# Gate tiles fetched back in sets of four through a re-laid DRAM scratch, with the gate and GELU buffers moved to match

A Trainium2 kernel in raw Bass, reviewed for correctness before it was run.

## The reference

~~~python
import jax, jax.numpy as jnp
from jax import lax
import numpy as np
D_MODEL = 1024
BATCH = 1
SEQ = 512
DEPTH = 1
CHUNK = 64
EPS = 1e-6
D_MIX = D_MODEL
ATT_HEADS = 8
ATT_KV_HEADS = 2
ATT_HEAD_DIM = 64
ATT_REP = ATT_HEADS // ATT_KV_HEADS
WINDOW = 128
WIN_CHUNKS = WINDOW // CHUNK
ATT_WIDTH = ATT_HEADS * ATT_HEAD_DIM
KV_WIDTH = ATT_KV_HEADS * ATT_HEAD_DIM
SGU_WIDTH = D_MIX - ATT_WIDTH
SGU_GROUPS = 4
SGU_GROUP_DIM = SGU_WIDTH // SGU_GROUPS
SGU_LEN = 128
IN_WIDTH = ATT_WIDTH + 2 * KV_WIDTH + 2 * SGU_WIDTH
PEER_HEADS = 8
N_KEYS = 128
N_EXPERTS = N_KEYS * N_KEYS
PEER_TOPK = 16
D_KEY = 256
D_HALF = D_KEY // 2
PEER_TOKEN_BLOCK = 128
kernel_name = "hybrid_swa_sink_gmlp_peer_block"
def _rms_norm(x, g):
    x32 = x.astype(jnp.float32)
    y = x32 * lax.rsqrt(jnp.mean(x32 * x32, axis=-1, keepdims=True) + EPS)
    return y.astype(x.dtype) * g
def _layer_norm(x, g):
    x32 = x.astype(jnp.float32)
    mu = jnp.mean(x32, axis=-1, keepdims=True)
    var = jnp.mean(jnp.square(x32 - mu), axis=-1, keepdims=True)
    return ((x32 - mu) * lax.rsqrt(var + EPS)).astype(x.dtype) * g
def _modulate(h, shift, scale):
    return h * (1 + scale[:, None, :]) + shift[:, None, :]
def _window_sink_attention(q, k, v, sinks):
    B, S = q.shape[:2]
    nc = S // CHUNK
    pad = WIN_CHUNKS - 1
    qc = q.reshape(B, nc, CHUNK, ATT_KV_HEADS, ATT_REP, ATT_HEAD_DIM)
    def band(t):
        t = t.reshape(B, nc, CHUNK, ATT_KV_HEADS, ATT_HEAD_DIM)
        t = jnp.pad(t, ((0, 0), (pad, 0), (0, 0), (0, 0), (0, 0)))
        return jnp.concatenate([t[:, i:i + nc] for i in range(WIN_CHUNKS)], axis=2)
    kb, vb = band(k), band(v)
    scores = jnp.einsum('bnqgrd,bnkgd->bngrqk', qc, kb).astype(jnp.float32) * (ATT_HEAD_DIM ** -0.5)
    key_chunk = jnp.arange(nc)[:, None] - pad + jnp.arange(WIN_CHUNKS * CHUNK)[None, :] // CHUNK
    valid = (key_chunk >= 0)[None, :, None, None, None, :]
    scores = jnp.where(valid, scores, jnp.finfo(jnp.float32).min)
    sink = jnp.broadcast_to(sinks.astype(jnp.float32).reshape(1, 1, ATT_KV_HEADS, ATT_REP, 1, 1),
                            scores.shape[:-1] + (1,))
    probs = jax.nn.softmax(jnp.concatenate([scores, sink], axis=-1), axis=-1)[..., :-1]
    out = jnp.einsum('bngrqk,bnkgd->bnqgrd', probs.astype(v.dtype), vb)
    return out.reshape(B, S, ATT_WIDTH)
def _spatial_gating(u, v, w_s, b_s, g_norm):
    B, S = u.shape[:2]
    nb = S // SGU_LEN
    vn = _layer_norm(v, g_norm).reshape(B, nb, SGU_LEN, SGU_GROUPS, SGU_GROUP_DIM)
    pos_chunk = jnp.arange(SGU_LEN) // CHUNK
    mask = pos_chunk[None, :] <= pos_chunk[:, None]
    w = jnp.where(mask[None], w_s, 0)
    mixed = jnp.einsum('gij,bnjgc->bnigc', w, vn) + b_s.T[None, None, :, :, None]
    return u * mixed.reshape(B, S, SGU_WIDTH)
def _peer(h, w_query, sub_keys, expert_down, expert_up):
    B, S, D = h.shape
    T = B * S
    xt = h.reshape(T, D)
    q = (xt @ w_query).reshape(T, PEER_HEADS, 2, D_HALF)
    s = jnp.einsum('thpd,hpnd->thpn', q, sub_keys).astype(jnp.float32)
    top_s, top_i = lax.top_k(s, PEER_TOPK)
    cand = (top_s[:, :, 0, :, None] + top_s[:, :, 1, None, :]).reshape(T, PEER_HEADS, PEER_TOPK * PEER_TOPK)
    best_s, best_c = lax.top_k(cand, PEER_TOPK)
    i1 = jnp.take_along_axis(top_i[:, :, 0], best_c // PEER_TOPK, axis=-1)
    i2 = jnp.take_along_axis(top_i[:, :, 1], best_c % PEER_TOPK, axis=-1)
    ids = (i1 * N_KEYS + i2).reshape(T, PEER_HEADS * PEER_TOPK)
    gates = jax.nn.softmax(best_s, axis=-1).reshape(T, PEER_HEADS * PEER_TOPK).astype(h.dtype)
    nb = T // PEER_TOKEN_BLOCK
    def block(args):
        xb, idb, gb = args
        a = jnp.einsum('tkd,td->tk', expert_down[idb], xb)
        act = jax.nn.gelu(a.astype(jnp.float32), approximate=False).astype(xb.dtype) * gb
        return jnp.einsum('tk,tkd->td', act, expert_up[idb])
    y = lax.map(block, (xt.reshape(nb, PEER_TOKEN_BLOCK, D),
                        ids.reshape(nb, PEER_TOKEN_BLOCK, -1),
                        gates.reshape(nb, PEER_TOKEN_BLOCK, -1)))
    return y.reshape(B, S, D)
def setup_inputs(seed: int = 0) -> dict:
    key = jax.random.key(seed)
    ks = jax.random.split(key, 20)
    D = D_MODEL
    nrm = lambda k, shape, s: jax.random.normal(k, shape, jnp.float32) * s
    gain = lambda k: 1.0 + nrm(k, (DEPTH, D), 0.05)
    return {
        "x": nrm(ks[0], (BATCH, SEQ, D), 1.0),
        "c": nrm(ks[1], (BATCH, D), 1.0),
        "w_ada": nrm(ks[2], (DEPTH, D, 6 * D), 0.5 * D ** -0.5),
        "b_ada": nrm(ks[3], (DEPTH, 6 * D), 0.01),
        "g_pre_mix": gain(ks[4]),
        "g_post_mix": gain(ks[5]),
        "g_pre_ffn": gain(ks[6]),
        "g_post_ffn": gain(ks[7]),
        "w_in": nrm(ks[8], (DEPTH, D, IN_WIDTH), D ** -0.5),
        "attn_sinks": nrm(ks[9], (DEPTH, ATT_HEADS), 1.0),
        "sgu_norm": 1.0 + nrm(ks[10], (DEPTH, SGU_WIDTH), 0.05),
        "sgu_w": nrm(ks[11], (DEPTH, SGU_GROUPS, SGU_LEN, SGU_LEN), SGU_LEN ** -0.5),
        "sgu_b": 1.0 + nrm(ks[12], (DEPTH, SGU_GROUPS, SGU_LEN), 0.1),
        "w_out": nrm(ks[13], (DEPTH, D_MIX, D), D_MIX ** -0.5),
        "peer_query": nrm(ks[14], (DEPTH, D, PEER_HEADS * D_KEY), D ** -0.5),
        "peer_keys": nrm(ks[15], (DEPTH, PEER_HEADS, 2, N_KEYS, D_HALF), D_HALF ** -0.5),
        "peer_down": nrm(ks[16], (DEPTH, N_EXPERTS, D), D ** -0.5),
        "peer_up": nrm(ks[17], (DEPTH, N_EXPERTS, D), D ** -0.5),
    }
def reference(x, c, w_ada, b_ada, g_pre_mix, g_post_mix, g_pre_ffn, g_post_ffn, w_in, attn_sinks,
              sgu_norm, sgu_w, sgu_b, w_out, peer_query, peer_keys, peer_down, peer_up):
    c_act = jax.nn.silu(c)
    o1 = ATT_WIDTH
    o2 = o1 + KV_WIDTH
    o3 = o2 + KV_WIDTH
    o4 = o3 + SGU_WIDTH
    for l in range(DEPTH):
        mod = c_act @ w_ada[l] + b_ada[l]
        sh1, sc1, gt1, sh2, sc2, gt2 = jnp.split(mod, 6, axis=-1)
        h = _modulate(_rms_norm(x, g_pre_mix[l]), sh1, sc1)
        z = h @ w_in[l]
        q, k, v, su, sv = jnp.split(z, [o1, o2, o3, o4], axis=-1)
        a_out = _window_sink_attention(q, k, v, attn_sinks[l])
        b_out = _spatial_gating(jax.nn.gelu(su, approximate=False), jax.nn.gelu(sv, approximate=False),
                                sgu_w[l], sgu_b[l], sgu_norm[l])
        mix = jnp.concatenate([a_out, b_out], axis=-1) @ w_out[l]
        x = x + gt1[:, None, :] * _rms_norm(mix, g_post_mix[l])
        h = _modulate(_rms_norm(x, g_pre_ffn[l]), sh2, sc2)
        y = _peer(h, peer_query[l], peer_keys[l], peer_down[l], peer_up[l])
        x = x + gt2[:, None, :] * _rms_norm(y, g_post_ffn[l])
    return x
_drawn_inputs = setup_inputs
def setup_inputs(seed=0):
    import zlib
    import numpy as np
    out = dict(_drawn_inputs(seed))
    spreads = {}
    factors = {'g_post_ffn': 4.136, 'attn_sinks': 4.288}
    for name, (base, spread) in spreads.items():
        noise = np.random.default_rng([zlib.crc32(name.encode()), seed]).standard_normal(out[name].shape)
        drawn = base * np.exp(spread * noise) if base else spread * noise
        out[name] = __import__('jax').numpy.asarray(drawn.astype(out[name].dtype))
    for name, factor in factors.items():
        out[name] = (out[name] * factor).astype(out[name].dtype)
    return out
~~~

## The kernel before

This version passed the check below.

Parts that the change does not touch are left out, as marked.

~~~python
from contextlib import ExitStack
import concourse.bass as bass
from concourse import mybir
F32 = mybir.dt.float32
F32R = mybir.dt.float32r
U32 = mybir.dt.uint32
ALU = mybir.AluOpType
ACT = mybir.ActivationFunctionType
AXX = mybir.AxisListType.X
P = 128
D = 1024
T = 512
KT = D // P
NB = T // P
HEADS, KV_HEADS, HD = 8, 2, 64
CHUNK = 64
ATT = HEADS * HD
KVW = KV_HEADS * HD
SGU = D - ATT
GROUPS = SGU // P
IN_W = ATT + 2 * KVW + 2 * SGU
K_AT, V_AT = ATT, ATT + KVW
U_AT, SV_AT = ATT + 2 * KVW, ATT + 2 * KVW + SGU
PH = 8
TOPK = 16
KEYS = 128
TILES = KEYS
EPS = 1e-6
LOWEST = -3.0e38
ADA_COLUMN_A = [2, 3, 0, 1]
ADA_ROW_1 = [4, 5]
ADA_COLUMN_B = [8, 9, 6, 7]
ADA_ROW_2 = [10, 11]
ADA_ORDER = ADA_COLUMN_A + ADA_ROW_1 + ADA_COLUMN_B + ADA_ROW_2
ADA_SLOTS = 3
SH1, SC1, SH2, SC2 = 0, 8, 24, 32
ROW_C, ROW_B, ROW_G1, ROW_G2, VECS = 0, 8, 56, 64, 72
Z_K, Z_Q, Z_V, Z_VS, Z_SV, Z_U, Z_JOBS = 0, 1, 5, 6, 7, 11, 15
Z_BANKS = [5, 6, 1, 2, 3] + [5, 6] * 5
Z_ADA = {2: 4, 3: 5, 4: 6, 5: 7, 6: 8, 7: 9, 9: 10, 10: 11}
HEAD_STEPS = 3 * 20 + 12
TB = 8
BY_POOL, BY_ACT = 2, 2
GB = NB - 1
TD = GB * P
PICKS = PH * TOPK
# ... lines 47 to 49 left out
SUMS = AT_1 + TOPK - ROWS_4
OUTS = 2 * GB
IN_FRONT, PER_HEAD, AT_PICKS, BETWEEN = 2, 5, 10, 3
TURNS, AFTER = TD // (2 * TB), 6
PICKS_G = IN_FRONT + PER_HEAD * (PH - 1) + AT_PICKS
FIRST_G = PICKS_G + BETWEEN
AFTER_G = FIRST_G + TURNS
EARLY = AFTER_G + AFTER
CHUNK_T = 64
CHUNKS = TD // CHUNK_T
TURNS_C = CHUNK_T // (2 * TB)
SLOTS = 3
assert FIRST_G % 2 == 0 and EARLY % 2 == 0
ROUNDS = (TILES - EARLY) // 2
def rounds_plan():
    steps, late = [], 0
    for r in range(ROUNDS):
        a = EARLY + 2 * r
        quota = EARLY * (r + 1) // (ROUNDS + 1) - late
        for half in range(2):
            steps.append(("D", a + half))
            for _ in range((quota + 1 - half) // 2):
                steps.append(("U", late))
                late += 1
            if r or half:
                steps.append(("U", a + half - 1))
    return steps + [("U", TILES - 1)] + [("U", n) for n in range(late, EARLY)]
PLAN = rounds_plan()
UPS = [n for kind, n in PLAN if kind == "U"]
UP_AT = {n: u for u, n in enumerate(UPS)}
assert sorted(UPS) == list(range(TILES))
AHEAD = 2
ROWS_KEPT, ROWS_HEADS, ROWS_ROUNDS = 4, 3, 2
ROWS = ROWS_KEPT + ROWS_HEADS + ROWS_ROUNDS
DOTS_HEAD, DOTS_PICKS, DOTS_TURNS = 3, 3, 16
FIRST_DOTS = 3
DOTS_ROUTING = DOTS_HEAD * (PH - FIRST_DOTS) + DOTS_PICKS
DOTS_EARLY = DOTS_ROUTING + DOTS_TURNS
assert DOTS_TURNS % ROWS_KEPT == 0
ROW_OPS = 2 * PICKS
def row_slot(n):
    if n < DOTS_ROUTING:
        return n % (ROWS_KEPT + ROWS_HEADS)
    if n < DOTS_EARLY:
        return (n - DOTS_ROUTING) % ROWS_KEPT
    k = (n - DOTS_EARLY) % (ROWS_KEPT + ROWS_ROUNDS)
    return k if k < ROWS_KEPT else k + ROWS_HEADS
def dots_by_turn(t):
    return DOTS_ROUTING + DOTS_TURNS * t // (TURNS - 1)
def row_before(n):
    return next((m for m in range(n - 1, -1, -1) if row_slot(m) == row_slot(n)), None)
def row_use(n):
    return sum(row_slot(m) == row_slot(n) for m in range(n + 1))
FREE_STEPS = 3
ROW_STEPS = len(PLAN) - FREE_STEPS
LAST_DOT = (PICKS - DOTS_EARLY) * ROW_STEPS // (ROW_OPS - DOTS_EARLY)
def rows_by_step(k):
    if k < LAST_DOT:
        return DOTS_EARLY + (PICKS - DOTS_EARLY) * (k + 1) // LAST_DOT
    if k < LAST_DOT + 2:
        return PICKS
    first = LAST_DOT + 2
    return PICKS + PICKS * min(k + 1 - first, ROW_STEPS - first) // (ROW_STEPS - first)
class Chain:
    def __init__(self, eng, sem):
# ... lines 115 to 134 left out
def build_block(nc, x, c, w_ada, b_ada, g_pre_mix, g_post_mix, g_pre_ffn, g_post_ffn, w_in, attn_sinks,
                sgu_norm, sgu_w, sgu_b, w_out, peer_query, peer_keys, peer_down, peer_up, down_t, keys_t, out):
    ctx = ExitStack()
    with ctx:
        def sem(name):
            return ctx.enter_context(nc.semaphore(name))
# ... lines 141 to 174 left out
        HTW = CHUNK + T
# ... lines 176 to 219 left out
        wqlo = [r(f"wqlo{i}", [KT, P], F32R) for i in range(2)]
        assert r.at <= ada_at + KT * 512 * 4
        htmp = [r(f"htmp{i}", [T]) for i in range(2)]
        pqT = [r(f"pqT{i}", [T]) for i in range(2)]
        score = [r(f"score{i}", [NB, KEYS]) for i in range(2)]
        hit = [r(f"hit{i}", [NB, TOPK, TOPK]) for i in range(2)]
        rows_heads = [r(f"rows{i}", [D]) for i in range(ROWS_KEPT, ROWS_KEPT + ROWS_HEADS)]
        rows_heads_end = r.at
        r = Region(nc, heads_at, wq_at)
# ... lines 229 to 247 left out
        hot_at = r.at
        assert hot_at <= wq_at
        pickT = r("pickT", [3, TD])
        onehot2 = [r(f"onehot2_{i}", [TB, KEYS]) for i in range(2)]
        gated1 = [r(f"gated1_{i}", [TB, KEYS]) for i in range(2)]
        stage_at = r.at
        stage = [r(f"stage{i}", [KEYS, CHUNK_T]) for i in range(2)]
        assert rows_heads_end <= r.at
        rows = [r(f"rows{i}", [D]) for i in range(ROWS_KEPT)] + rows_heads
        r = Region(nc, modc_at, modc_at + 48 * 4)
        own = [r(f"own{i}", [3, BY_POOL]) for i in range(2)]
        r = Region(nc, heads_at, picked_at)
        up = [Region(nc, rest_at, hT_at)("up0", [D])] + [r(f"up{i}", [D]) for i in range(1, SLOTS)]
        y = r("y", [D])
        r = Region(nc, hot_at, stage_at)
        uhi = [r("uhi0", [D], F32R)]
        ulo = [r("ulo0", [D], F32R)]
        ahi = [r(f"ahi{i}", [TD], F32R) for i in range(SLOTS)]
        alo = [r(f"alo{i}", [TD], F32R) for i in range(SLOTS)]
        r = Region(nc, stage_at, stage_at + KEYS * CHUNK_T * 4)
        uhi += [r(f"uhi{i}", [D], F32R) for i in range(1, SLOTS)]
        ulo += [r(f"ulo{i}", [D], F32R) for i in range(1, SLOTS)]
        gate = [r(f"gate{i}", [TD]) for i in range(SLOTS)]
        gelu = [r(f"gelu{i}", [TD]) for i in range(SLOTS)]
        rows += [r(f"rows{ROWS - 2}", [D])]
        r = Region(nc, stage_at + KEYS * CHUNK_T * 4, stage_at + 2 * KEYS * CHUNK_T * 4)
        rows += [r(f"rows{ROWS - 1}", [D])]
        yn = [r(f"yn{i}", [D]) for i in range(2)]
        junk = r("junk", [D])
        bank = [ctx.enter_context(nc.psum_tensor(f"bank{i}", [P, 512], F32)) for i in range(8)]
        gates_dram = nc.dram_tensor("gates_dram", [TILES, KEYS, TD], F32).ap()
        gel_dram = nc.dram_tensor("gel_dram", [EARLY, P, TD], F32).ap()
        x_v = x[0].rearrange("(b p) d -> b p d", p=P)
        out_v = out[0].rearrange("(b p) d -> b p d", p=P)
        ada_v = w_ada[0].rearrange("(k p) n -> p k n", p=P)
        w_in_v = w_in[0].rearrange("(k p) n -> p k n", p=P)
        w_out_v = w_out[0].rearrange("(k p) n -> p k n", p=P)
        wq_v = peer_query[0].rearrange("(k p) n -> p k n", p=P)
        down_v = down_t
        up_v = peer_up[0].rearrange("(n p) d -> n p d", p=P)
        def row(ap):
            return ap.broadcast_to([P] + list(ap.shape[1:]))
        def one(view, n):
            return view[bass.ds(n, 1)].rearrange("o p m -> (o p) m")
        def one_down(n):
            return down_v[bass.ds(n, 1)].rearrange("o p k e -> (o p) k e")
        rows_in, sgw_in, misc_in, w_out_in = sem("rows_in"), sem("sgw_in"), sem("misc_in"), sem("w_out_in")
        w_qkv_in, w_sv_in, w_u_in = sem("w_qkv_in"), sem("w_sv_in"), sem("w_u_in")
        x_in = [sem(f"x_in{i}") for i in range(NB)]
        ada_in = [sem(f"ada_in{i}") for i in range(ADA_SLOTS)]
        gp_in, keys_in = sem("gp_in"), sem("keys_in")
        wq_in = [sem(f"wq_in{i}") for i in range(2)]
        stored = [sem(f"stored{i}") for i in range(2)]
        down_in = [sem(f"down_in{i}") for i in range(2)]
        gel_out = [sem(f"gel_out{i}") for i in range(2)]
        up_in = [sem(f"up_in{i}") for i in range(SLOTS)]
        gate_in = [sem(f"gate_in{i}") for i in range(SLOTS)]
        gel_in = [sem(f"gel_in{i}") for i in range(SLOTS)]
        row_in = [sem(f"row_in{i}") for i in range(ROWS)]
        stored_part = [sem(f"stored_part{i}") for i in range(2)]
        out_done = sem("out_done")
        ident_ok, zeros_ok = sem("ident_ok"), sem("zeros_ok")
        pe_rows, pe_wT, pe_ada, pe_h1, pe_z = (sem(n) for n in ("pe_rows", "pe_wT", "pe_ada", "pe_h1", "pe_z"))
        pe_s, pe_pt, pe_o, pe_sgu, pe_mix = (sem(n) for n in ("pe_s", "pe_pt", "pe_o", "pe_sgu", "pe_mix"))
        pe_h2, pe_q, pe_sc, pe_pick = (sem(n) for n in ("pe_h2", "pe_q", "pe_sc", "pe_pick"))
        pe_g, pe_d, pe_y, pe_hn = (sem(n) for n in ("pe_g", "pe_d", "pe_y", "pe_hn"))
        pe_u = sem("pe_u")
        act_silu, act_ss, act_root, act_h1, act_z, act_sv = (
            sem(n) for n in ("act_silu", "act_ss", "act_root", "act_h1", "act_z", "act_sv"))
        act_s, act_exp, act_pt, act_o = (sem(n) for n in ("act_s", "act_exp", "act_pt", "act_o"))
        act_h2, act_wq, act_q, act_sc, act_gexp, act_pick, act_g = (
            sem(n) for n in ("act_h2", "act_wq", "act_q", "act_sc", "act_gexp", "act_pick", "act_g"))
        act_far, act_hit = sem("act_far"), sem("act_hit")
        act_away, act_hot = sem("act_away"), sem("act_hot")
# ... lines 322 to 333 left out
        dve_dlo = sem("dve_dlo")
        dve_act, dve_alo, dve_ulo = sem("dve_act"), sem("dve_alo"), sem("dve_ulo")
        dve_ids, dve_row, dve_coef, dve_out = (sem(n) for n in ("dve_ids", "dve_row", "dve_coef", "dve_out"))
        pool_wq, pool_off, pool_hit, pool_hot, pool_own, pool_idx, pool = (
# ... lines 338 to 340 left out
        def _(sp):
# ... lines 342 to 385 left out
            def store_gel(n, s):
                sp.wait_ge(act_gelu, n + 1)
                sp.dma_start(one(gel_dram, n), gel[s][:]).then_inc(gel_out[s], 16)
            def next_down(n, s):
                sp.wait_ge(dve_dlo, n + 1)
# ... lines 391 to 407 left out
                a = IN_FRONT + PER_HEAD * (h - 1)
                if h + 1 < PH:
                    next_wq(h + 1, 0)
                for n in range(a, a + 2):
                    early(n)
                if h + 1 < PH:
                    next_wq(h + 1, 1)
                for n in range(a + 2, a + PER_HEAD):
                    early(n)
            for n in range(IN_FRONT + PER_HEAD * (PH - 1), FIRST_G):
                early(n)
            def load_up(u):
                if u >= SLOTS:
                    sp.wait_ge(dve_ulo, u - SLOTS + 1)
                sp.dma_start(up[u % SLOTS][:], one(up_v, UPS[u])).then_inc(up_in[u % SLOTS], 16)
            def load_gate(u):
                if u >= SLOTS:
                    sp.wait_ge(dve_act, u - SLOTS + 1)
                sp.dma_start(gate[u % SLOTS][:], one(gates_dram, UPS[u])).then_inc(gate_in[u % SLOTS], 16)
            def load_gel(u):
                if UPS[u] < EARLY:
                    if u >= SLOTS:
                        sp.wait_ge(dve_alo, u - SLOTS + 1)
                    sp.dma_start(gelu[u % SLOTS][:], one(gel_dram, UPS[u])).then_inc(gel_in[u % SLOTS], 16)
            load_up(0)
            sp.wait_ge(act_pick, 3)
            for u in range(1, SLOTS):
                load_up(u)
            for n in range(FIRST_G, EARLY - 2):
                early(n)
            for s in range(2):
                sp.wait_ge(gel_out[s], 16 * (AFTER_G // 2))
            sp.wait_ge(stored[0], 16 * (CHUNKS // 2))
            for u in range(SLOTS):
                load_gel(u)
            early(EARLY - 2)
            sp.wait_ge(stored[1], 16 * (CHUNKS // 2 - 1))
            sp.wait_ge(stored_part[0], 32)
            for u in range(SLOTS):
                load_gate(u)
            early(EARLY - 1)
            next_down(EARLY, 0)
            def in_part0(n):
                return n < 16 or EARLY <= n < EARLY + 16
            whole_u = next(u for u, n in enumerate(UPS) if not in_part0(n))
            assert all(n < AFTER_G or n >= EARLY for n in UPS[:whole_u])
            u = SLOTS
            for kind, n in PLAN:
                if kind == "D":
                    if n + 3 < TILES:
                        next_down(n + 1, (n + 1) % 2)
                elif u < TILES:
                    if u == whole_u:
                        sp.wait_ge(stored_part[1], 32)
                        for s in range(2):
                            sp.wait_ge(gel_out[s], 16 * (EARLY // 2))
                    load_gate(u)
                    load_gel(u)
                    load_up(u)
                    u += 1
            for n, b in enumerate((GB, 0, 1, 2)):
                sp.wait_ge(dve_out, n + 1)
                sp.dma_start(out_v[b], x1[:, b, :]).then_inc(out_done, 16)
            sp.wait_ge(out_done, 16 * NB)
        @block.gpsimd
        def _(gp):
            gp.memset(ident[:], 0.0).then_inc(pool, 1)
            gp.memset(ones[:], 1.0).then_inc(ident_ok, 1)
            gp.iota(iota[:], pattern=[[1, P]], base=0, channel_multiplier=0,
                    allow_small_or_imprecise_dtypes=True).then_inc(ident_ok, 1)
            gp.wait_ge(pool, 1)
            gp.affine_select(out=ident[:], in_=ident[:], compare_op=ALU.not_equal, fill=1.0, base=0,
                             pattern=[[-1, P]], channel_multiplier=1).then_inc(ident_ok, 1)
            gp.wait_ge(ident_ok, 3)
            gp.memset(hT[:, :, 0:CHUNK], 0.0).then_inc(zeros_ok, 1)
            gp.wait_ge(zeros_ok, 1)
# ... lines 484 to 497 left out
            def weigh_hits(h):
# ... lines 499 to 501 left out
                for s in range(2):
                    gp.wait_ge(act_hit, 2 * h + s + 1)
                    gp.tensor_tensor(hit[s][:], hit[s][:],
                                     topf[h % 2][:, s].unsqueeze(2).broadcast_to([P, NB, TOPK, TOPK]),
                                     ALU.mult).then_inc(pool_hit, 1)
                if h + 3 < PH:
                    split_wq(h + 3, 0)
            def gather(n):
                before = row_before(n)
                if before is not None:
                    gp.wait_ge(dve_row, before + 1)
                gp.wait_ge(dve_ids, n % PICKS // TOPK + 1)
                table = peer_down if n < PICKS else peer_up
                at = bass.IndirectOffsetOnAxis(ap=ids[:, n % PICKS:n % PICKS + 1], axis=0)
                gp.indirect_dma_start(rows[row_slot(n)][:], None, table[0], at).then_inc(row_in[row_slot(n)], 16)
            for h in range(2):
                for s in range(2):
# ... lines 519 to 526 left out
            for h in range(PH):
                if h >= FIRST_DOTS - 1:
                    gathers(min(DOTS_HEAD * (h + 1 - FIRST_DOTS) + ROWS_KEPT + ROWS_HEADS, DOTS_ROUTING))
                measure_hits(h)
                weigh_hits(h)
            gathers(DOTS_ROUTING + ROWS_KEPT)
            gp.wait_ge(act_pick, 3)
            ch = Chain(gp, pool_own)
            def hot_rows(m, u):
                if m >= 2:
                    gp.wait_ge(pe_g, 2 * m - 2)
                    gp.wait_ge(pool_hot, BY_POOL * (m - 1))
                ch.link(gp.tensor_copy(own[u][:], pickT[:, :, m * TB + TB - BY_POOL:m * TB + TB]))
                gp.nop(nofuse=True)
                for k in range(BY_POOL):
                    gp.tensor_scalar(gated1[u][:, TB - BY_POOL + k, :], iota[:], own[u][:, 0, k:k + 1], own[u][:, 2, k:k + 1],
                                     ALU.is_equal, ALU.mult).then_inc(pool_hot, 1)
            for t in range(TURNS):
                for u in range(2):
                    hot_rows(2 * t + u, u)
                if t:
                    gathers(dots_by_turn(max(t - 2, 0)) + ROWS_KEPT)
            gathers(DOTS_EARLY + ROWS_KEPT)
            gp.wait_ge(stored[0], 16 * (CHUNKS // 2))
            for n in range(asked, ROW_OPS):
                if n == DOTS_EARLY + ROWS_KEPT + ROWS_ROUNDS - 1:
                    gp.wait_ge(stored[1], 16 * (CHUNKS // 2 - 1))
                    gp.wait_ge(stored_part[0], 32)
                    gp.wait_ge(stored_part[1], 32)
                gather(n)
        @block.scalar
        def _(act):
            act.dma_start(sgw[:], sgu_w[0].rearrange("g i j -> i g j")).then_inc(sgw_in, 16)
            act.wait_ge(rows_in, 64)
            act.activation(vecs[0:KT, :], vecs[0:KT, :], ACT.Silu).then_inc(act_silu, 1)
            for b in range(NB):
                act.wait_ge(x_in[b], 16)
                act.activation(xn1[:, b, :], x1[:, b, :], ACT.Square, accum_out=ssq[:, b:b + 1]).then_inc(act_ss, 1)
            act.wait_ge(dve_ms, 1)
            act.activation(root[:, 0:NB], ssq[:, 0:NB], ACT.Sqrt).then_inc(act_root, 1)
            act.wait_ge(dve_mod, 1)
# ... lines 568 to 595 left out
            for m in range(Z_JOBS):
                act.wait_ge(pe_z, m + 1)
                got = bank[Z_BANKS[m]]
                if m == Z_K:
                    act.activation(kT[:, CHUNK:], got[:], ACT.Copy).then_inc(act_z, 1)
                elif m < Z_V:
                    act.activation(qT[:, m - Z_Q, :], got[:], ACT.Copy, scale=HD ** -0.5).then_inc(act_z, 1)
                elif m < Z_SV:
                    dst = v if m == Z_V else vs
                    act.activation(dst[:].rearrange("p b n -> p (b n)"), got[:], ACT.Copy).then_inc(act_z, 1)
                elif m < Z_U:
                    act.activation(sv[:, m - Z_SV, :], got[:], ACT.Gelu, accum_out=svsum[:, m - Z_SV:m - Z_SV + 1]).then_inc(act_z, 1)
                else:
                    act.activation(uT[:, m - Z_U, :], got[:], ACT.Gelu).then_inc(act_z, 1)
                if m == Z_SV:
                    act.wait_ge(dve_ada, 2 * 10)
# ... lines 612 to 672 left out
            def early_gelu(n, s, first=False):
                act.wait_ge(pe_d, n + 1)
                if not first:
                    act.wait_ge(gel_out[s], 8 * (n - s))
                act.activation(gel[s][:], bank[7 * s][:, 0:TD], ACT.Gelu).then_inc(act_gelu, 1)
            def early(n, s, first=False):
                early_gelu(n, s, first=first)
# ... lines 680 to 708 left out
            for h in range(1, PH):
                a = IN_FRONT + PER_HEAD * (h - 1)
                for s in range(2):
# ... lines 712 to 714 left out
                    if h + 1 < PH:
                        weights_hi(h + 1, (s,))
                    if s == 0 and h >= 2:
                        hits(h - 2)
                scores_of_out(h, (0, 1))
# ... lines 720 to 734 left out
            for k in range(3):
                act.wait_ge(pe_pick, k + 1)
                act.activation(pickT[:, k, :], bank[4 + k][:, 0:TD], ACT.Copy).then_inc(act_pick, 1)
            act.wait_ge(act_pick, 3)
            def hot_rows(m, u):
                for k in range(TB - BY_ACT, TB):
                    act.activation(onehot2[u][:, k, :], iota[:], ACT.Abs, bias=pickT[:, 1, m * TB + k:m * TB + k + 1],
                                   scale=-1.0).then_inc(act_away, 1)
                act.wait_ge(act_away, BY_ACT * (m + 1))
                own = onehot2[u][:, TB - BY_ACT:, :]
                act.activation(own, own, ACT.Relu, bias=ones[:, 0:1], scale=-1.0).then_inc(act_hot, 1)
            def gates_out(w, i, u):
                for s in range(2):
                    act.wait_ge(pe_g, 4 * (TURNS_C * w + i) + 2 * u + s + 1)
                    act.activation(
                        stage[w % 2][:, :, i * (2 * TB) + u * TB + 4 * s:i * (2 * TB) + u * TB + 4 * s + 4],
                        bank[1 + 2 * u + s][:].rearrange("p (t i) -> p i t", t=4),
                        ACT.Copy).then_inc(act_g, 1)
            def store_chunk(w, keys_1, signal):
                act.dma_start(gates_dram[keys_1, :, w * CHUNK_T:(w + 1) * CHUNK_T].rearrange("i p t -> p i t"),
                              stage[w % 2][:, keys_1, :]).then_inc(signal, 16)
            def store_turns(w):
                act.wait_ge(act_g, (w + 1) * (CHUNK_T // 4))
                if w < CHUNKS - 1:
                    store_chunk(w, slice(0, KEYS), stored[w % 2])
                else:
                    store_chunk(w, slice(0, 16), stored_part[0])
                    store_chunk(w, slice(EARLY, EARLY + 16), stored_part[0])
                    store_chunk(w, slice(16, EARLY), stored_part[1])
                    store_chunk(w, slice(EARLY + 16, KEYS), stored_part[1])
            for u in range(2):
                hot_rows(u, u)
            for n in range(PICKS_G, FIRST_G):
                early(n, n % 2)
            for w in range(CHUNKS):
                if w >= 2:
                    act.wait_ge(stored[w % 2], 16 * (w // 2))
# ... lines 772 to 780 left out
            def parts_hi(u):
                j = u % SLOTS
                act.wait_ge(dve_act, u + 1)
                if u >= SLOTS:
                    act.wait_ge(pe_u, u - SLOTS + 1)
                act.activation(ahi[j][:], gelu[j][:], ACT.Copy).then_inc(act_ahi, 1)
                act.wait_ge(up_in[j], 16 * (u // SLOTS + 1))
                act.activation(uhi[j][:], up[j][:], ACT.Copy).then_inc(act_uhi, 1)
            def fused_gelu(n):
                act.wait_ge(pe_d, n + 1)
                if n < EARLY + 2:
                    act.wait_ge(gel_out[n % 2], 16 * (EARLY // 2))
                else:
                    act.wait_ge(dve_act, UP_AT[n - 2] + 1)
                act.activation(gel[n % 2][:], bank[7 * (n % 2)][:, 0:TD], ACT.Gelu).then_inc(act_gelu, 1)
            for n in range(AFTER_G, EARLY):
                early(n, n % 2)
            act.wait_ge(stored[0], 16 * (CHUNKS // 2))
            for u in range(AHEAD):
                parts_hi(u)
            u = AHEAD
            for k, (kind, n) in enumerate(PLAN):
                if kind == "D":
                    fused_gelu(n)
# ... lines 805 to 825 left out
        def _(ve):
# ... lines 827 to 851 left out
            ch.link(ve.tensor_copy(wT[0:CHUNK, :, :], got[0:CHUNK]))
            ve.tensor_copy(wT[CHUNK:P, :, CHUNK:P], got[CHUNK:P, :, CHUNK:P]).then_inc(dve_wT, 1)
            multiply_ada(0)
            ve.wait_ge(act_ss, NB)
# ... lines 856 to 858 left out
            for b in range(NB):
                ve.tensor_scalar(xn1[:, b, :], x1[:, b, :], root[:, b:b + 1], None, ALU.mult).then_inc(dve_xn1, 1)
            def add_bias(first):
                ch.mark(ve.tensor_tensor(modc[:, first:first + KT], bank[0][:, first:first + KT],
# ... lines 863 to 874 left out
            for j in range(0, KT, 2):
                ve.wait_ge(pe_h1, j + 1)
                ve.tensor_scalar(hT[:, j, CHUNK:], bank[1 + j % 4][:], scale1[:, j:j + 1],
                                 modc[:, SH1 + j:SH1 + j + 1], ALU.mult, ALU.add).then_inc(dve_h1, 1)
            def gate_half(n, gg, s):
                ve.wait_ge(pe_ada, n + 1)
# ... lines 881 to 893 left out
            def softmax_back(b):
# ... lines 895 to 898 left out
                ch.link(ve.reciprocal(asum[:], asum[:]))
                ve.tensor_tensor(s[:], s[:], asum[:].unsqueeze(2).broadcast_to([P, HEADS, P]), ALU.mult).then_inc(dve_p, 1)
            def spatial(g):
                ve.wait_ge(pe_sgu, g + 1)
                dst = catT[:, 4 + g, :]
                ch.link(ve.tensor_tensor(dst.rearrange("p (b i) -> p b i", b=NB),
                                         bank[5 + g % 2][:].rearrange("p (b i) -> p b i", b=NB),
                                         sgub[:, g].unsqueeze(1).broadcast_to([P, NB, P]), ALU.add))
                ve.tensor_tensor(dst, dst, uT[:, g, :], ALU.mult).then_inc(dve_sgu, 1)
            multiply_ada(4)
            multiply_ada(5)
# ... lines 910 to 934 left out
            for b in range(NB):
                ve.scalar_tensor_tensor(out=sv[:, b, :], in0=sv[:, b, :], scalar=root[:, 4 + b:5 + b], in1=sgun[:],
                                        op0=ALU.mult, op1=ALU.mult).then_inc(dve_vn, 1)
            softmax_back(3)
            for g in range(GROUPS):
# ... lines 940 to 944 left out
            for b in range(NB):
# ... lines 946 to 950 left out
                for s in range(2):
                    half = slice(s * 512, s * 512 + 512)
                    ve.scalar_tensor_tensor(out=xn2[:, b, half], in0=bank[1 + 2 * (b % 2) + s][:],
                                            scalar=root[:, 8 + b:9 + b], in1=gg1[:, half],
                                            op0=ALU.mult, op1=ALU.mult).then_inc(dve_mix, 1)
                ve.wait_ge(dve_mix, 2 * b + 2)
                ve.tensor_tensor(x1[:, b, :], x1[:, b, :], xn2[:, b, :], ALU.add).then_inc(dve_x1, 1)
# ... lines 958 to 960 left out
                ch.link(ve.reciprocal(root[:, 12 + b:13 + b], root[:, 12 + b:13 + b]))
                ve.tensor_scalar(xn2[:, b, :], x1[:, b, :], root[:, 12 + b:13 + b], None, ALU.mult).then_inc(dve_xn2, 1)
            add_bias(SC2)
            add_bias(SH2)
            ch.wait()
            ch.link(make_scale(scale2, SC2, ROW_G2))
            for j in range(KT + 1):
                if j < KT:
# ... lines 969 to 972 left out
                    ve.tensor_scalar(htmp[j % 2][:], bank[3 + j % 4][:], scale2[:, j:j + 1],
                                     modc[:, SH2 + j:SH2 + j + 1], ALU.mult, ALU.add).then_inc(dve_htmp, 1)
                if j >= 1:
                    ve.wait_ge(act_h2, j)
# ... lines 977 to 1009 left out
            def row_op(n):
                k = row_slot(n)
                ve.wait_ge(row_in[k], 16 * row_use(n))
                if n < PICKS:
                    ve.scalar_tensor_tensor(out=rows[k][:], in0=rows[k][:], scalar=1.0, in1=h2nat[:], op0=ALU.mult,
                                            op1=ALU.mult, accum_out=dots[:, n:n + 1]).then_inc(dve_row, 1)
                elif n == PICKS:
                    ve.wait_ge(act_g3, 1)
                    ve.tensor_tensor(coef[:], gel3[:], gate3[:], ALU.mult).then_inc(dve_coef, 1)
                    ve.wait_ge(dve_coef, 1)
                    ve.tensor_scalar(y[:], rows[k][:], coef[:, 0:1], None, ALU.mult).then_inc(dve_row, 1)
                else:
                    ve.wait_ge(dve_row, n)
                    ve.scalar_tensor_tensor(out=y[:], in0=rows[k][:], scalar=coef[:, n - PICKS:n - PICKS + 1], in1=y[:],
                                            op0=ALU.mult, op1=ALU.add).then_inc(dve_row, 1)
            def select(h):
                ve.wait_ge(pool_hit, 2 * h + 2)
# ... lines 1027 to 1103 left out
            ve.tensor_tensor(pick[:, 2], best[:], bsum[:].unsqueeze(3).broadcast_to([P, NB, PH, TOPK]),
                             ALU.mult).then_inc(dve_pick, 1)
            next_lo()
            select(PH - 1)
# ... lines 1108 to 1114 left out
            def hot_rows(m, u):
                some = TB - BY_ACT
                ve.tensor_tensor(onehot2[u][:, 0:some, :], iota[:].unsqueeze(1).broadcast_to([P, some, KEYS]),
                                 pickT[:, 1, m * TB:m * TB + some].unsqueeze(2).broadcast_to([P, some, KEYS]),
                                 ALU.is_equal).then_inc(dve_hot, 1)
                for k in range(TB - BY_POOL):
                    ve.tensor_scalar(gated1[u][:, k, :], iota[:], pickT[:, 0, m * TB + k:m * TB + k + 1],
                                     pickT[:, 2, m * TB + k:m * TB + k + 1], ALU.is_equal, ALU.mult).then_inc(dve_hot, 1)
            for u in range(2):
                hot_rows(u, u)
                next_lo()
            assert next(lows, None) is None
            down_lo(FIRST_G, 0)
            def gates_turn(t, e):
                for u in range(2):
                    ve.wait_ge(pe_g, 4 * t + 2 * u - 2)
                    hot_rows(2 * t + u, u)
                down_lo(FIRST_G + t, e)
                for n in range(dots_by_turn(t - 1), dots_by_turn(t)):
                    row_op(n)
            for t in range(1, TURNS):
                gates_turn(t, t % 2)
            def activations(u):
                j = u % SLOTS
                got = gelu[j] if UPS[u] < EARLY else gel[UPS[u] % 2]
                if UPS[u] < EARLY:
                    ve.wait_ge(gel_in[j], 16 * sum(UPS[m] < EARLY for m in range(j, u + 1, SLOTS)))
                else:
                    ve.wait_ge(act_gelu, UPS[u] + 1)
                    if u >= SLOTS:
                        ve.wait_ge(dve_alo, u - SLOTS + 1)
                ve.wait_ge(gate_in[j], 16 * (u // SLOTS + 1))
                ve.tensor_tensor(gelu[j][:], got[:], gate[j][:], ALU.mult).then_inc(dve_act, 1)
            def parts_lo(u):
                j = u % SLOTS
                ve.wait_ge(act_ahi, u + 1)
                ve.tensor_tensor(alo[j][:], gelu[j][:], ahi[j][:].bitcast(F32), ALU.subtract).then_inc(dve_alo, 1)
                ve.wait_ge(act_uhi, u + 1)
                ve.tensor_tensor(ulo[j][:], up[j][:], uhi[j][:].bitcast(F32), ALU.subtract).then_inc(dve_ulo, 1)
            for n in range(AFTER_G, EARLY):
                down_lo(n, n % 2)
            for n in range(EARLY, EARLY + 2):
                down_lo(n, n % 2)
            for u in range(AHEAD):
                activations(u)
            for u in range(AHEAD):
                parts_lo(u)
            u, done = AHEAD, DOTS_EARLY
            for k, (kind, n) in enumerate(PLAN):
                if kind == "U" and u < TILES:
                    activations(u)
                for m in range(done, rows_by_step(k)):
                    row_op(m)
                    done = m + 1
                if kind == "D" and n + 2 < TILES:
                    down_lo(n + 2, n % 2)
                elif kind == "U" and u < TILES:
                    parts_lo(u)
                    u += 1
            assert done == ROW_OPS
            def residual(b, normed):
                ve.tensor_tensor(x1[:, b, :], x1[:, b, :], normed[:], ALU.add).then_inc(dve_out, 1)
# ... lines 1177 to 1180 left out
            ch.link(ve.scalar_tensor_tensor(out=yn[0][:], in0=y[:], scalar=root[:, 19:20], in1=gg2[:],
                                            op0=ALU.mult, op1=ALU.mult))
            residual(GB, yn[0])
            for b in range(GB):
# ... lines 1185 to 1191 left out
                for s in range(2):
                    half = slice(s * 512, s * 512 + 512)
                    ch.mark(ve.scalar_tensor_tensor(out=yn[(b + 1) % 2][:, half], in0=bank[1 + 2 * b + s][:],
                                                    scalar=root[:, 16 + b:17 + b], in1=gg2[:, half],
                                                    op0=ALU.mult, op1=ALU.mult))
                ch.wait()
                residual(b, yn[(b + 1) % 2])
        @block.tensor
        def _(pe):
# ... lines 1201 to 1418 left out
            def gate_products(m, u, first=False):
                pe.wait_ge(dve_hot, (1 + TB - BY_POOL) * (m + 1))
                for s in range(2):
# ... lines 1422 to 1424 left out
                    if not first:
                        pe.wait_ge(act_g, 2 * m + s - 3)
                    for k in range(4):
                        last = pe.matmul(bank[1 + 2 * u + s][:, k * P:(k + 1) * P], onehot2[u][:, 4 * s + k, :],
# ... lines 1429 to 1450 left out
            def multiply_last_ups():
                last = (TILES - 2, TILES - 1)
                pe.wait_ge(dve_alo, TILES)
                pe.wait_ge(dve_ulo, TILES)
                for b in range(GB):
                    for u in last:
                        for q in (2 * b, 2 * b + 1):
                            done = up_part(u % SLOTS, q, last=u == last[1])
                            if u == last[1]:
                                done.then_inc(pe_y, 1)
            pe.wait_ge(act_g, TD // 4)
            u = 0
            for kind, n in PLAN:
# ... lines 1464 to 1469 left out
_INS = ["x", "c", "w_ada", "b_ada", "g_pre_mix", "g_post_mix", "g_pre_ffn", "g_post_ffn", "w_in", "attn_sinks",
        "sgu_norm", "sgu_w", "sgu_b", "w_out", "peer_query", "peer_keys", "peer_down", "peer_up"]
def kernel(**inputs):
# ... lines 1473 to 1481 left out
    args = [nc.dram_tensor(n, a.shape, mybir.dt.from_np(a.dtype), kind="ExternalInput").ap() for n, a in arrays.items()]
    result = nc.dram_tensor("out_x", arrays["in_x"].shape, F32, kind="ExternalOutput").ap()
# ... lines 1484 to 1487 left out
~~~

## The change

The change replaces the per-tile reload of the routing gates with one DMA per four tiles, so fewer and larger transfers feed the last phase. `gates_dram` becomes `[CHUNKS, KEYS, TILES, CHUNK_T]`, which makes each chunk store a direct copy and gives each set read contiguous runs of 256 elements. Early tiles and late tiles each have a pair of set buffers, and the next set is requested two tiles before its first use. The GELU buffers and the last two row slots move within the reused regions to make room.

~~~diff
--- before.py
+++ after.py
@@ -77,8 +77,10 @@
 PLAN = rounds_plan()
 UPS = [n for kind, n in PLAN if kind == "U"]
 UP_AT = {n: u for u, n in enumerate(UPS)}
 assert sorted(UPS) == list(range(TILES))
+GSET = 4
+assert EARLY % GSET == 0 and TILES % GSET == 0 and 2 * GSET <= 16
 AHEAD = 2
 ROWS_KEPT, ROWS_HEADS, ROWS_ROUNDS = 4, 3, 2
 ROWS = ROWS_KEPT + ROWS_HEADS + ROWS_ROUNDS
 DOTS_HEAD, DOTS_PICKS, DOTS_TURNS = 3, 3, 16
@@ -263,20 +265,22 @@
         uhi = [r("uhi0", [D], F32R)]
         ulo = [r("ulo0", [D], F32R)]
         ahi = [r(f"ahi{i}", [TD], F32R) for i in range(SLOTS)]
         alo = [r(f"alo{i}", [TD], F32R) for i in range(SLOTS)]
+        gelu = [r(f"gelu{i}", [TD]) for i in range(2)]
         r = Region(nc, stage_at, stage_at + KEYS * CHUNK_T * 4)
         uhi += [r(f"uhi{i}", [D], F32R) for i in range(1, SLOTS)]
         ulo += [r(f"ulo{i}", [D], F32R) for i in range(1, SLOTS)]
-        gate = [r(f"gate{i}", [TD]) for i in range(SLOTS)]
-        gelu = [r(f"gelu{i}", [TD]) for i in range(SLOTS)]
-        rows += [r(f"rows{ROWS - 2}", [D])]
+        gelu += [r("gelu2", [TD])]
+        gate = [[r(f"gate{g}_0", [CHUNKS, GSET, CHUNK_T])] for g in range(2)]
         r = Region(nc, stage_at + KEYS * CHUNK_T * 4, stage_at + 2 * KEYS * CHUNK_T * 4)
-        rows += [r(f"rows{ROWS - 1}", [D])]
+        for g in range(2):
+            gate[g].append(r(f"gate{g}_1", [CHUNKS, GSET, CHUNK_T]))
+        rows += [r(f"rows{i}", [D]) for i in range(ROWS_KEPT + ROWS_HEADS, ROWS)]
         yn = [r(f"yn{i}", [D]) for i in range(2)]
         junk = r("junk", [D])
         bank = [ctx.enter_context(nc.psum_tensor(f"bank{i}", [P, 512], F32)) for i in range(8)]
-        gates_dram = nc.dram_tensor("gates_dram", [TILES, KEYS, TD], F32).ap()
+        gates_dram = nc.dram_tensor("gates_dram", [CHUNKS, KEYS, TILES, CHUNK_T], F32).ap()
         gel_dram = nc.dram_tensor("gel_dram", [EARLY, P, TD], F32).ap()
         x_v = x[0].rearrange("(b p) d -> b p d", p=P)
         out_v = out[0].rearrange("(b p) d -> b p d", p=P)
         ada_v = w_ada[0].rearrange("(k p) n -> p k n", p=P)
@@ -300,9 +304,9 @@
         stored = [sem(f"stored{i}") for i in range(2)]
         down_in = [sem(f"down_in{i}") for i in range(2)]
         gel_out = [sem(f"gel_out{i}") for i in range(2)]
         up_in = [sem(f"up_in{i}") for i in range(SLOTS)]
-        gate_in = [sem(f"gate_in{i}") for i in range(SLOTS)]
+        gate_in = [[sem(f"gate_in{g}_{i}") for i in range(2)] for g in range(2)]
         gel_in = [sem(f"gel_in{i}") for i in range(SLOTS)]
         row_in = [sem(f"row_in{i}") for i in range(ROWS)]
         stored_part = [sem(f"stored_part{i}") for i in range(2)]
         out_done = sem("out_done")
@@ -419,12 +423,12 @@
             def load_up(u):
                 if u >= SLOTS:
                     sp.wait_ge(dve_ulo, u - SLOTS + 1)
                 sp.dma_start(up[u % SLOTS][:], one(up_v, UPS[u])).then_inc(up_in[u % SLOTS], 16)
-            def load_gate(u):
-                if u >= SLOTS:
-                    sp.wait_ge(dve_act, u - SLOTS + 1)
-                sp.dma_start(gate[u % SLOTS][:], one(gates_dram, UPS[u])).then_inc(gate_in[u % SLOTS], 16)
+            def load_gates(n):
+                g, k = int(n >= EARLY), n % EARLY // GSET
+                sp.dma_start(gate[g][k % 2][:], gates_dram[:, :, n:n + GSET, :].rearrange("w p i t -> p w i t")
+                             ).then_inc(gate_in[g][k % 2], 16)
             def load_gel(u):
                 if UPS[u] < EARLY:
                     if u >= SLOTS:
                         sp.wait_ge(dve_alo, u - SLOTS + 1)
@@ -437,35 +441,37 @@
                 early(n)
             for s in range(2):
                 sp.wait_ge(gel_out[s], 16 * (AFTER_G // 2))
             sp.wait_ge(stored[0], 16 * (CHUNKS // 2))
+            sp.wait_ge(act_g, TD // 4)
             for u in range(SLOTS):
                 load_gel(u)
             early(EARLY - 2)
             sp.wait_ge(stored[1], 16 * (CHUNKS // 2 - 1))
             sp.wait_ge(stored_part[0], 32)
-            for u in range(SLOTS):
-                load_gate(u)
+            for n in (0, EARLY):
+                load_gates(n)
             early(EARLY - 1)
             next_down(EARLY, 0)
-            def in_part0(n):
-                return n < 16 or EARLY <= n < EARLY + 16
-            whole_u = next(u for u, n in enumerate(UPS) if not in_part0(n))
-            assert all(n < AFTER_G or n >= EARLY for n in UPS[:whole_u])
+            assert all(n < AFTER_G or n >= EARLY for n in UPS[:SLOTS])
             u = SLOTS
             for kind, n in PLAN:
                 if kind == "D":
                     if n + 3 < TILES:
                         next_down(n + 1, (n + 1) % 2)
                 elif u < TILES:
-                    if u == whole_u:
-                        sp.wait_ge(stored_part[1], 32)
+                    if u == SLOTS:
                         for s in range(2):
                             sp.wait_ge(gel_out[s], 16 * (EARLY // 2))
-                    load_gate(u)
                     load_gel(u)
                     load_up(u)
                     u += 1
+                    ahead = UPS[u - 1] + 2
+                    if ahead % GSET == 0 and ahead not in (EARLY, TILES):
+                        sp.wait_ge(stored_part[1], 32)
+                        if ahead % EARLY >= 2 * GSET:
+                            sp.wait_ge(dve_act, UP_AT[ahead - GSET - 1] + 1)
+                        load_gates(ahead)
             for n, b in enumerate((GB, 0, 1, 2)):
                 sp.wait_ge(dve_out, n + 1)
                 sp.dma_start(out_v[b], x1[:, b, :]).then_inc(out_done, 16)
             sp.wait_ge(out_done, 16 * NB)
@@ -548,9 +554,9 @@
                     gathers(dots_by_turn(max(t - 2, 0)) + ROWS_KEPT)
             gathers(DOTS_EARLY + ROWS_KEPT)
             gp.wait_ge(stored[0], 16 * (CHUNKS // 2))
             for n in range(asked, ROW_OPS):
-                if n == DOTS_EARLY + ROWS_KEPT + ROWS_ROUNDS - 1:
+                if n == DOTS_EARLY + ROWS_KEPT:
                     gp.wait_ge(stored[1], 16 * (CHUNKS // 2 - 1))
                     gp.wait_ge(stored_part[0], 32)
                     gp.wait_ge(stored_part[1], 32)
                 gather(n)
@@ -750,10 +756,9 @@
                         stage[w % 2][:, :, i * (2 * TB) + u * TB + 4 * s:i * (2 * TB) + u * TB + 4 * s + 4],
                         bank[1 + 2 * u + s][:].rearrange("p (t i) -> p i t", t=4),
                         ACT.Copy).then_inc(act_g, 1)
             def store_chunk(w, keys_1, signal):
-                act.dma_start(gates_dram[keys_1, :, w * CHUNK_T:(w + 1) * CHUNK_T].rearrange("i p t -> p i t"),
-                              stage[w % 2][:, keys_1, :]).then_inc(signal, 16)
+                act.dma_start(gates_dram[w, :, keys_1, :], stage[w % 2][:, keys_1, :]).then_inc(signal, 16)
             def store_turns(w):
                 act.wait_ge(act_g, (w + 1) * (CHUNK_T // 4))
                 if w < CHUNKS - 1:
                     store_chunk(w, slice(0, KEYS), stored[w % 2])
@@ -1142,10 +1147,13 @@
                 else:
                     ve.wait_ge(act_gelu, UPS[u] + 1)
                     if u >= SLOTS:
                         ve.wait_ge(dve_alo, u - SLOTS + 1)
-                ve.wait_ge(gate_in[j], 16 * (u // SLOTS + 1))
-                ve.tensor_tensor(gelu[j][:], got[:], gate[j][:], ALU.mult).then_inc(dve_act, 1)
+                g, k = int(UPS[u] >= EARLY), UPS[u] % EARLY // GSET
+                ve.wait_ge(gate_in[g][k % 2], 16 * (k // 2 + 1))
+                ve.tensor_tensor(gelu[j][:].rearrange("p (w t) -> p w t", w=CHUNKS),
+                                 got[:].rearrange("p (w t) -> p w t", w=CHUNKS),
+                                 gate[g][k % 2][:, :, UPS[u] % GSET, :], ALU.mult).then_inc(dve_act, 1)
             def parts_lo(u):
                 j = u % SLOTS
                 ve.wait_ge(act_ahi, u + 1)
                 ve.tensor_tensor(alo[j][:], gelu[j][:], ahi[j][:].bitcast(F32), ALU.subtract).then_inc(dve_alo, 1)
~~~

## The check

The check is the build for the chip, then a run in the instruction-level simulator with its race detector on. The run must end, and the outputs must be finite and agree with the reference within bounds. The ways it can end:

A. it passes
B. a data race: two accesses to the same memory (SBUF, PSUM or DRAM) that nothing orders, a PSUM bank conflict among them
C. a semaphore race: a wait that different increments can meet, or an increment or clear that is not ordered with a wait and can change what the wait sees
D. deadlock or hang: instructions wait on each other for ever, whether the build finds the cycle, the simulator stops, or the run times out
E. NaN or inf turns up in an output or on the way
F. wrong values: finite, but they differ from the reference by more than the check allows
G. a read of memory that was never written or still holds another tile's data, or an access out of bounds
H. the build refuses the kernel: no space, an operand or instruction that the hardware rules do not allow, or a check of the builder such as low-precision accumulation
I. the chip stops the program with an error

## The review, before the run

**Set schedule, the least trusted place.** The constants give `FIRST_G` = 50, `AFTER_G` = 74, `EARLY` = 80 and `ROUNDS` = 24. The first round's quota is 80·1//25 = 3, so `UPS` begins 0, 1, 2, 80, 3, 4, 81, 5, 82, 6, 7, 83, 8, 84, 9, 10.

Before the loop, `for n in (0, EARLY): load_gates(n)` fetches only tiles 0–3 and 80–83. Every other set must come from `ahead = UPS[u - 1] + 2`, evaluated after `u += 1` in a loop that starts at `u = SLOTS` = 3. The loop therefore looks at `UPS[3]` onward and never at tiles 0, 1 and 2.

The early set 4–7 needs `ahead == 4`, so it needs tile 2, which sits at index 2. The values actually visited are 82, 5, 6, 83, 7, 84, 8 and so on. Sets 84 and 8 are requested, but `load_gates(4)` is never issued.

**Consequence on the Vector engine.** `activations(5)` handles tile 4, so g = 0 and k = 1, and it waits for `gate_in[0][1]` to reach 16. That semaphore is raised only by early sets with odd k: 4, 12, 20 and later. Set 4 does not exist, so the first possible raise is `load_gates(12)`, requested after `UPS[15]` = 10.

**Whether SP can reach set 12.** The Vector engine runs `activations(u)` and then `parts_lo(u)` in order. Blocked at u = 5, it has left `dve_act` = 5 and `dve_ulo` = 5. SP passes `load_up(7)`, which needs `dve_ulo` 5, and stops at `load_up(8)`, which needs 6.

Even past that, set 12 waits for `dve_act >= UP_AT[7] + 1` = 11. SP and the Vector engine wait on each other for ever; the Tensor and Scalar engines starve behind them. No stale gate is read, because the wait blocks first.

**Other sets.** Late set 84 is requested at tile 82, index 8. Set 8 waits for tile 3's `dve_act`, the last reader of `gate[0][0]`. Apart from the missing set, each buffer is refilled only after its last reader, and counts of 16·(k//2+1) match one load per set.

**Space.**
- The hot region holds 17408 + 3072 = 20480 bytes of 20992.
- The first stage region holds 16384 + 1536 + 12288 = 30208 of 32768.
- The second holds 12288 + 8192 + 8192 + 4096 = 32768, an exact fit.

**GELU buffers over `gated1[1]`.** The new `sp.wait_ge(act_g, TD // 4)` waits for all 96 evacuations. Each follows `pe_g`, so the matmul reads of `gated1` are finished and the DMA write is ordered. `gelu2` lies in stage 0 behind `stored[0]`.

**Gate buffers over the stages.** The first two loads follow `stored[0]` = 48, `stored[1]` = 32 and `stored_part[0]` = 32. That covers chunks 0–4 and chunk 5's keys 0–15 and 80–95. Any load into stage 1 follows `sp.wait_ge(stored_part[1], 32)`.

**Row slots 7 and 8.** Both now lie in stage 1. The first use is n = 38 = `DOTS_EARLY + ROWS_KEPT`, exactly where the moved waits stand.

**GELU reload.** The `gel_out` wait moved to `u == SLOTS`. All early stores must already be issued by then: the loop issues none, and the old version waited for the same total. Safe.

**Layout and shapes.** The store writes `[p, key, t]` into `gates_dram[w, :, keys_1, :]`. The load reads `p w i t`, and the multiply picks `[:, :, UPS[u] % GSET, :]` as `[P, 6, 64]`, matching the reshaped GELU. Numerics are unchanged.

Chances: A 2%, B 2%, C 1%, D 91%, E 0%, F 1%, G 1%, H 2%, I 0%.

Forecast: D.

## The result

The version deadlocked.

~~~text
DeadlockException: Deadlock detected!
simulate(): machine quiescent with 12 timeline(s) still parked — deadlock:
  core 0 I-13116: parked on SemWait { wait: SyncWait { sync_type: semaphore, id: 221, ant_name: Some("dve_alo"), wait_mode: sem_ge_imm, wait_value: Some(6), wait_reg: None }, receive_overhead_ns: 12 }
  core 0 I-1901: parked on SemWait { wait: SyncWait { sync_type: semaphore, id: 224, ant_name: Some("dve_row"), wait_mode: sem_ge_imm, wait_value: Some(41), wait_reg: None }, receive_overhead_ns: 8 }
  core 0 I-4267: parked on SemWait { wait: SyncWait { sync_type: semaphore, id: 220, ant_name: Some("dve_act"), wait_mode: sem_ge_imm, wait_value: Some(6), wait_reg: None }, receive_overhead_ns: 4 }
  core 0 I-658: parked on SemWait { wait: SyncWait { sync_type: semaphore, id: 222, ant_name: Some("dve_ulo"), wait_mode: sem_ge_imm, wait_value: Some(6), wait_reg: None }, receive_overhead_ns: 0 }
  core 0 I-7447: parked on SemWait { wait: SyncWait { sync_type: semaphore, id: 128, ant_name: Some("gate_in0_1"), wait_mode: sem_ge_imm, wait_value: Some(16), wait_reg: None }, receive_overhead_ns: 7 }
  core 0 I-7449: parked on DeviceAcquire { device: Engine { engine: DVE, component: WAIT_STAGE }, role: OTHER, parts: DeviceParts { mask: 65535, mode: 0 } }
  core 0 I-7451: parked on DeviceAcquire { device: Engine { engine: DVE, component: WAIT_STAGE }, role: OTHER, parts: DeviceParts { mask: 65535, mode: 0 } }
  core 0 I-7453: parked on DeviceAcquire { device: Engine { engine: DVE, component: WAIT_STAGE }, role: OTHER, parts: DeviceParts { mask: 65535, mode: 0 } }
  core 0 I-7455: parked on DeviceAcquire { device: Engine { engine: DVE, component: WAIT_STAGE }, role: OTHER, parts: DeviceParts { mask: 65535, mode: 0 } }
  core 0 I-7457: parked on DeviceAcquire { device: Engine { engine: DVE, component: WAIT_STAGE }, role: OTHER, parts: DeviceParts { mask: 65535, mode: 0 } }
  core 0 I-7459: parked on DeviceAcquire { device: Engine { engine: DVE, component: WAIT_STAGE }, role: OTHER, parts: DeviceParts { mask: 65535, mode: 0 } }
  core 0 I-7462: parked on DeviceAcquire { device: Engine { engine: DVE, component: WAIT_STAGE }, role: OTHER, parts: DeviceParts { mask: 65535, mode: 0 } }
  Core 0: DVE waits for SP, SP waits for DVE.
  Core 0: DVE is stuck at I-7447 (TensorTensor, kernel.py:1153): gate_in0_1 (Sem128) is 0 and must be >= 16. SP I-696 (DMACopy, kernel.py:429) would add 16, but comes 20 instructions after I-658, where SP is stuck; 8 more instructions would add to it.
[cut]
~~~

## The repair

A later version passed the same check. Against the failing version:

~~~diff
--- before.py
+++ after.py
@@ -458,25 +458,25 @@
                 if kind == "D":
                     if n + 3 < TILES:
                         next_down(n + 1, (n + 1) % 2)
                 elif u < TILES:
                     if u == SLOTS:
                         for s in range(2):
                             sp.wait_ge(gel_out[s], 16 * (EARLY // 2))
                     load_gel(u)
                     load_up(u)
+                    for first in range(0, TILES, GSET):
+                        if first % EARLY and max(UP_AT[first - 2], SLOTS) == u:
+                            sp.wait_ge(stored_part[1], 32)
+                            if first % EARLY >= 2 * GSET:
+                                sp.wait_ge(dve_act, UP_AT[first - GSET - 1] + 1)
+                            load_gates(first)
                     u += 1
-                    ahead = UPS[u - 1] + 2
-                    if ahead % GSET == 0 and ahead not in (EARLY, TILES):
-                        sp.wait_ge(stored_part[1], 32)
-                        if ahead % EARLY >= 2 * GSET:
-                            sp.wait_ge(dve_act, UP_AT[ahead - GSET - 1] + 1)
-                        load_gates(ahead)
             for n, b in enumerate((GB, 0, 1, 2)):
                 sp.wait_ge(dve_out, n + 1)
                 sp.dma_start(out_v[b], x1[:, b, :]).then_inc(out_done, 16)
             sp.wait_ge(out_done, 16 * NB)
         @block.gpsimd
         def _(gp):
             gp.memset(ident[:], 0.0).then_inc(pool, 1)
             gp.memset(ones[:], 1.0).then_inc(ident_ok, 1)
             gp.iota(iota[:], pattern=[[1, P]], base=0, channel_multiplier=0,
~~~

## Why

**The fault.** Two places on the sync engine request gate sets. The first is `for n in (0, EARLY): load_gates(n)`, which fetches the sets of tiles 0–3 and 80–83.

The second is in the loop. After `u += 1`, `ahead = UPS[u - 1] + 2` requests a set when tile `ahead - 2` is the one just handled. That loop starts at `u = SLOTS`, so it never looks at indices 0, 1 and 2.

The first round's quota is 80·1//25 = 3, and the plan yields `UPS` = 0, 1, 2, 80, 3, 4, 81, 5, 82, 6, 7, 83, 8, 84, 9, 10, … Set 4–7 needs `ahead == 4`, so it needs tile 2, at index 2. `load_gates(4)` is therefore never emitted.

**The order of events.** On the Vector engine, `activations(5)` handles tile 4, so g = 0 and k = 1. It waits for `gate_in[0][1]` to reach 16. That is I-7447: "gate_in0_1 (Sem128) is 0 and must be >= 16". `parts_lo(5)`, which would raise `dve_ulo` from 5 to 6, comes later in that engine's code.

On the sync engine, `load_up(8)` waits for `dve_ulo` = 8 − 3 + 1 = 6. That is I-658. The first load that would raise `gate_in0_1` comes later in that engine's code. It is set 12, requested after `UPS[15]` = 10, and the tool calls it I-696.

So the sync engine waits for an increment behind the Vector engine's wait, and the Vector engine waits for one behind the sync engine's wait.

**The other parked waits fit.**
- `dve_act` at 6 is `parts_hi(5)` on the Scalar engine.
- `dve_row` at 41 fits a GpSimd gather. The Vector engine finished 34 + 94·5//73 = 40 row operations by step 4 and blocked at step 5.
- `dve_alo` at 6 fits the Tensor engine's product for u = 5, whose lines are left out.

**The count is short, not merely late.** The early half has 20 sets, and the 10 with odd k share `gate_in[0][1]`. The tool finds I-696 and "8 more instructions", which is 9. The last wait asks for 16·(19//2 + 1) = 160 against 144 available. I-696 is not the missing load; it would carry set 12 to a wait meant for set 4. Letting the sync engine run further ahead would not have helped (not run).

**The repair.** The test `max(UP_AT[first - 2], SLOTS) == u` removes the fault. For `first` = 4 it gives max(2, 3) = 3, so set 4 is requested on the loop's first trip that loads, after `load_up(3)`. That call needs only `dve_ulo` = 1, which the Vector engine reaches with set 0 alone.

Iterating over `first` gives each set one trigger, and `first % EARLY` leaves out the two sets loaded before the loop. The inner `stored_part[1]` wait still protects set 4's buffer in the second stage.

This is a cure: the missing transfer now exists, and the Vector engine's wait is unchanged.

All other sets have `UP_AT[first - 2]` ≥ 3 and are requested at the same point as before. Moving `u += 1` below the block only lets the test use the index just handled. The `stored_part[1]` wait and the `dve_act` wait are the old ones with `first` in place of `ahead`.

**Not settled.** The tool output is cut, and no engine name is printed for the `dve_alo`, `dve_row` and `dve_act` waits. Nothing shown says whether sets of four are faster.

## On a chip

Yes: the load of set 4 is missing from the program itself, and every other load that raises the semaphore stands behind the sync engine's own wait, so the same semaphore wait could never be met on a chip and the run would time out. This rests on the code's own counts and on the Trainium skill's page "Debugging Trainium Hangs", which names unsatisfiable semaphore waits as a cause of hangs; no chip run is shown.

## The review in hindsight

The review was right, in both the letter and the mechanism. The step that decided it was writing out `UPS` and setting the prefetch condition against the loop's start: set 4–7 "needs tile 2, which sits at index 2", while the loop "looks at `UPS[3]` onward".

It then carried both engines forward with counts. It named the Vector engine's wait at `activations(5)` and the sync engine's stop at `load_up(8)` for `dve_ulo` 6, and both are the waits in the tool's message.

It also saw that set 12 would be the first load to raise `gate_in[0][1]`, and that this load lies behind the sync engine's own wait.

One small gap: it said that the Tensor and Scalar engines would starve, and left out the GpSimd gathers. The parked `dve_row` wait at 41 fits those. It does not touch the conclusion.

## What to carry to other kernels

When a prefetch is triggered by an earlier item and some first items are handled by a separate prologue, list every set and find the one statement that requests it. A trigger that falls among the prologue's items is lost unless the prologue makes that request itself or the loop does, ahead of any wait on work that needs it. Count the DMAs that raise each semaphore against its last wait: here 9 loads of 16 stood against a wait for 160. In a deadlock report, an instruction that "would add 16" may carry a different item from the one the waiter needs, so check which load it is before trying to move it earlier.
